# A change to a kernel

A Trainium2 kernel in raw Bass. Each change is traced through the code before it is run; then its result is given, and at the end why.

## The inputs

From the reference program:

~~~python
D_MODEL = 2048
BATCH = 1
SEQ = 256
DEPTH = 2
S5_WIDTH = D_MODEL // 4
S5_GROUP = 16
S5_GROUPS = S5_WIDTH // S5_GROUP
S5_STATE = 64
HEAD_DIM = 64
ATTN_HEADS = 8
ATTN_KV_HEADS = 2
ATTN_WIDTH = ATTN_HEADS * HEAD_DIM
IDX_HEADS = 4
IDX_DIM = 64
TOPK_MAX = 256
Q_BLOCK = 128
SSD_WIDTH = D_MODEL // 2
SSD_HEAD_DIM = 64
SSD_HEADS = SSD_WIDTH // SSD_HEAD_DIM
SSD_GROUPS = 2
SSD_STATE = 128
SSD_CONV = 4
SSD_CHUNK = 128
SSD_XBC = SSD_WIDTH + 2 * SSD_GROUPS * SSD_STATE
MEM_LEN = 256
MEM_HEADS = 4
MEM_WIDTH = MEM_HEADS * HEAD_DIM
N_BRANCH = 4
ROPE_THETA = 500000.0
ROPE_DIM = HEAD_DIM // 4
DEEPNORM_ALPHA = (2 * DEPTH) ** 0.25
DEEPNORM_BETA = (8 * DEPTH) ** -0.25
LN_EPS = 1e-5
RMS_EPS = 1e-5
IN_WIDTH = sum(w for _, w in SPLITS)
kernel_name = "hybrid_s5_dsa_ssd_deepnorm"
~~~

The reference program's inputs, by name, type and shape:

~~~text
x: float32 [1, 256, 2048]
mem: float32 [1, 256, 2048]
positions: int32 [1, 256]
w_in: float32 [2, 2048, 13908]
b_gate: float32 [2, 8192]
s5_lam_re: float32 [2, 32, 64]
s5_lam_im: float32 [2, 32, 64]
s5_log_dt: float32 [2, 32]
s5_b_re: float32 [2, 32, 64, 16]
s5_b_im: float32 [2, 32, 64, 16]
s5_c_re: float32 [2, 32, 16, 64]
s5_c_im: float32 [2, 32, 16, 64]
s5_d: float32 [2, 32, 16]
s5_w_glu: float32 [2, 512, 512]
s5_b_glu: float32 [2, 512]
ssd_conv_w: float32 [2, 4, 1536]
ssd_conv_b: float32 [2, 1536]
ssd_dt_bias: float32 [2, 16]
ssd_a_log: float32 [2, 16]
ssd_d: float32 [2, 16]
ssd_norm_g: float32 [2, 1024]
mem_w_kv: float32 [2, 2048, 512]
w_br_s5: float32 [2, 512, 2048]
w_br_attn: float32 [2, 512, 2048]
w_br_ssd: float32 [2, 1024, 2048]
w_br_mem: float32 [2, 256, 2048]
w_out: float32 [2, 2048, 2048]
ln_g: float32 [2, 2048]
ln_b: float32 [2, 2048]
~~~

## The kernel

This version passes the check below. Parts that the changes do not touch are left out, as marked.

~~~python
import math
from contextlib import ExitStack
import numpy as np
import concourse.bass as bass
from concourse import mybir
F32 = mybir.dt.float32
I32 = mybir.dt.int32
ALU = mybir.AluOpType
ACT = mybir.ActivationFunctionType
AX = mybir.AxisListType
P = 128
D = 2048
SEQ = 256
DEPTH = 2
KT = D // P
MT = SEQ // P
BANK = 512
S5W, G5, H5, P5 = 512, 32, 16, 64
PAIRS = G5 // 2
Q5 = 4
C5 = SEQ // Q5
HD = 64
AH, AKV, IH = 8, 2, 4
TOPK = 64
SSDW, SSDH, SSDN, SSDG = 1024, 16, 128, 2
XBC = SSDW + 2 * SSDG * SSDN
XT = XBC // P
CONV = 4
MEMH = 4
NB = 4
ROPE = 16
THETA = 500000.0
ALPHA = (2 * DEPTH) ** 0.25
LN_EPS = 1e-5
RMS_EPS = 1e-5
IDX_SCALE = (IH ** -0.5) * (HD ** -0.5)
ATT_SCALE = HD ** -0.5
MASKED = -1e30
TAKEN = -3e38
GELU_C = math.sqrt(2.0 / math.pi)
ROUND = 12582912.0
TWO_PI = (6.28125, 0.0019340515136718750, 1.2556659146e-06)
PI_LO = 3.1415925
UNIT = KT * P
KB = (S5W + AH * HD + SSDW + MEMH * HD) // P
SLOT = KB * P
NSLOT = 3
ROPED = AH + AKV + IH + 1
C_V = ROPED * HD
C_IW = C_V + AKV * HD
C_DT = C_IW + IH
TOKW = C_DT + SSDH
SMALL = TOKW - 2 * BANK
PARAMS = (('lre', PAIRS), ('lim', PAIRS), ('ldt', PAIRS), ('bre', PAIRS * H5), ('bim', PAIRS * H5),
          ('cre', PAIRS * H5), ('cim', PAIRS * H5), ('dsk', PAIRS), ('bglu', S5W // P), ('cw', XT * CONV),
          ('cb', XT), ('dtb', SSDH), ('alog', SSDH), ('dh', SSDH), ('ng', SSDW // P), ('bg', KT * NB))
PW = sum(n for _, n in PARAMS)
PO = {}
_o = 0
for _n, _w in PARAMS:
    PO[_n] = (_o, _o + _w)
    _o += _w
STREAM = ([('u5', i) for i in range(4)] + [('small', 0)] + [('xbc', i) for i in range(XT)]
          + [('tok', i) for i in range(8)] + [('z5', i) for i in range(4)] + [('glu', 0)]
          + [('zssd', i) for i in range(8)] + [('zatt', i) for i in range(4)]
          + [('qmem', i) for i in range(2)] + [('kmem', i) for i in range(2)] + [('zmem', i) for i in range(2)]
          + [('vmem', i) for i in range(2)])
for _d in range(KT):
# ... lines 69 to 72 left out
AT = {u: n for n, u in enumerate(STREAM)}
WIDTH = {'small': KT * SMALL, 'branch': SLOT}
def build(nc, x, x_t, mem_t, pos, w, par, ln_g, ln_b, out):
    ctx = ExitStack()
    with ctx:
        def sb(name, shape, dt=F32):
            return ctx.enter_context(nc.sbuf_tensor(name, shape, dt))
        sems = []
        def sem(name):
            s = ctx.enter_context(nc.semaphore(name))
            sems.append(s)
            return s
# ... lines 85 to 99 left out
        U = sb("U", [P, PAIRS, C5])
        wide = sb("wide", [P, 2 * D])
        W5 = wide[:, :].rearrange("p (r g n) -> p r g n", r=2, g=PAIRS)
# ... lines 103 to 106 left out
        GD = sb("GD", [P, 2, PAIRS, Q5 + 1, 2 * H5])
        BD = sb("BD", [P, 2, PAIRS, 2 * H5])
        ST = sb("ST", [P, C5 + 1, 2, PAIRS])
        y5 = sb("y5", [P, 4, SEQ])
        z5 = sb("z5", [P, 4, SEQ])
        sflat = ST[:, 1:C5 + 1, :, :].rearrange("p c r g -> p (c r g)")
        K5 = sflat[0:32, :]
        zssd = sflat.rearrange("p (m n) -> p m n", m=MT)
# ... lines 115 to 119 left out
        tok = sb("tok", [P, MT, TOKW])
# ... lines 121 to 123 left out
        LG = gflat[:, 0:2 * BANK].rearrange("p (a n) -> p a n", a=2)
# ... lines 125 to 131 left out
        xb = sb("xb", [P, XT, SEQ + CONV - 1])
        xflat = xb[:, :, :].rearrange("p f t -> p (f t)")
        zatt = xflat[:, 0:1024].rearrange("p (f t) -> p f t", f=4)
# ... lines 135 to 150 left out
        tg = sb("tg", [P, 2, NB, SEQ])
# ... lines 152 to 156 left out
        gp = [ctx.enter_context(nc.psum_tensor(f"gp{i}", [P, BANK], F32)) for i in range(4)]
        sp = [ctx.enter_context(nc.psum_tensor(f"sp{i}", [P, BANK], F32)) for i in range(4)]
# ... lines 159 to 177 left out
        def pv(name, rows=P):
            a, b = PO[name]
            return prm[0:rows, a:b]
        def after(eng, s):
            n = [0]
            def link(ins, also=None):
                n[0] += 1
                ins.then_inc(s, 1)
                eng.wait_ge(s, n[0])
            return link
        def signals(eng, step):
            count = {}
            def tell(ins, s):
                count[s.num] = count.get(s.num, 0) + 1
                ins.then_inc(s, 1)
                eng.wait_ge(s, count[s.num])
            return (lambda ins: tell(ins, step)), tell
        def wrap_angle(v, link, src, dst, t, quarter):
            link(v.tensor_scalar(t, src, 1.0 / (2 * math.pi), quarter, ALU.mult, ALU.add))
            link(v.tensor_scalar(t, t, ROUND, None, ALU.add))
            link(v.tensor_scalar(t, t, -ROUND, None, ALU.add))
            link(v.scalar_tensor_tensor(dst, t, -TWO_PI[0], src, ALU.mult, ALU.add))
            for part in TWO_PI[1:]:
                link(v.scalar_tensor_tensor(dst, t, -part, dst, ALU.mult, ALU.add))
            if quarter:
                link(v.tensor_scalar(dst, dst, quarter * 2 * math.pi, PI_LO, ALU.add, ALU.min))
            else:
                link(v.tensor_scalar(dst, dst, PI_LO, None, ALU.min))
            return v.tensor_scalar(dst, dst, -PI_LO, None, ALU.max)
        with nc.Block() as block:
            @block.sync
            def _(s):
                s.dma_start(posi[:], pos).then_inc(c_in, 16)
                s.dma_start(xT[:], x_t).then_inc(x_in, 16)
                s.dma_start(out, x).then_inc(xout, 16)
                s.wait_ge(x_in, 16)
                s.wait_ge(xout, 16)
# ... lines 215 to 249 left out
            def _(a):
                a.wait_ge(c_arg, 1)
                a.activation(cs[:], cs[:], ACT.Sin).then_inc(c_out, 1)
                a.wait_ge(c_out, 1)
# ... lines 254 to 256 left out
        JOBS = ([('u5', i, 1) for i in range(4)] + [('small', 0, 2)] + [('xbc', i, 1) for i in range(XT)]
# ... lines 258 to 261 left out
        START = {}
# ... lines 263 to 266 left out
        NPROJ = nbank
        LAST = {('small', 0): AT['small', 0], ('tok', 0): AT['tok', 3], ('tok', 1): AT['tok', 7],
                ('zssd', 0): AT['zssd', 3], ('zssd', 1): AT['zssd', 7], ('vmem', 0): AT['vmem', 1]}
        BATCH = ([(True, 0, [(2 * j, 0), (2 * j + 1, 0), (2 * j, 1), (2 * j + 1, 1)]) for j in range(2)]
                 + [(True, 1, [(j, 0), (j, 1)]) for j in range(4)]
                 + [(False, qb, [(j, 0), (j, 1)]) for qb in range(MT) for j in range(2)])
        NSPARSE = sum(sparse for sparse, _, _ in BATCH)
        KOF = [(0, 4), (4, 8), (8, 16), (16, 18)]
        def keys_of(b):
            sparse, qb, _ = BATCH[b]
            return P if sparse and qb == 0 else SEQ
        def steps(c):
            return slice(CONV - 1 + c * P, CONV - 1 + (c + 1) * P)
        dt, da, acs, eacs, dec = (dts[:, i] for i in range(5))
        xdd = mg[:, :, :].rearrange("p a n -> p (a n)")
        with nc.Fori(0, DEPTH) as layer:
            with nc.Block() as block:
# ... lines 284 to 324 left out
                def _(t):
                    def unit(kind, i=0):
                        n = AT[kind, i]
                        t.wait_ge(slot_full[n % NSLOT], 16 * (n // NSLOT + 1))
                        return ring[:, n % NSLOT, :]
                    def bank_free(n):
                        if n >= 4:
                            t.wait_ge(taken, n - 3)
                    def proj_t(kind, i, moving=xT):
                        b = START[kind, i]
                        wt = unit(kind, i)
                        bank_free(b)
                        for k in range(KT):
                            mm = t.matmul(gp[b % 4][:, 0:SEQ], wt[:, k * P:(k + 1) * P], moving[:, k, :],
                                          start=k == 0, stop=k == KT - 1)
                        mm.then_inc(units_done, 1)
                    def proj_m(kind, i, n, cols, src=xT, then=lambda j: None):
                        b = START[kind, i]
                        per = KT // n
                        bank_free(b + 1)
                        for j in range(n):
                            wt = unit(kind, i * n + j)
                            for m in range(MT):
                                for k in range(per):
                                    kk = j * per + k
                                    mm = t.matmul(gp[(b + m) % 4][:, 0:cols], src[:, kk, m * P:(m + 1) * P],
                                                  wt[:, k * cols:(k + 1) * cols], start=kk == 0, stop=kk == KT - 1)
                            mm.then_inc(units_done, 1)
                            then(j)
                    def four(out_bank, tiles, done):
                        for j, tile in enumerate(tiles):
                            mm = t.transpose(out_bank[:, j * P:(j + 1) * P], tile, ident[:])
                        mm.then_inc(done, 1)
                    for i in range(4):
                        proj_t('u5', i)
                    proj_m('small', 0, 1, SMALL)
                    t.wait_ge(v5_ready, 1)
                    for r in range(2):
                        for q in range(4):
                            if r:
                                t.wait_ge(w5_out, q + 1)
                            four(sp[q], [V5[:, r, gi * P:(gi + 1) * P] for gi in range(4 * q, 4 * q + 4)], w5_ps)
                    t.wait_ge(g5_ready, 1)
                    for q in range(4):
                        t.wait_ge(w5_out, 5 + q)
                        for j in range(4):
                            gi = 4 * q + j
                            for r in range(2):
                                mm = t.matmul(sp[q][0:32, j * P:(j + 1) * P], BD[:, r, gi, :],
                                              GD[:, r, gi, 0:Q5, :].rearrange("p j h -> p (j h)"),
                                              start=r == 0, stop=r == 1)
                        mm.then_inc(k5_ps, 1)
                    for i in range(0, 6):
                        proj_t('xbc', i)
                    t.wait_ge(taken, 4)
                    t.wait_ge(k5_out, 4)
                    for q in range(4):
# ... lines 382 to 399 left out
                            mm = t.matmul(sp[1][:, n * P:(n + 1) * P], xb[:, 8 + g, steps(c)],
                                          xb[:, 10 + g, steps(c)], start=True, stop=True)
                    mm.then_inc(cb_ps, 1)
                    for n in range(5):
                        if n >= 2:
                            t.wait_ge(xs_out, n - 1)
                        four(sp[2 + n % 2], [xb[:, 4 * (n % 2) + j, steps(n // 2)] for j in range(4)] if n < 4 else
                             [xb[:, 8 + g, steps(0)] for g in range(SSDG)], xs_ps)
                    for i in range(4):
                        proj_t('z5', i)
                    t.wait_ge(scan_done, 1)
                    t.wait_ge(t5_out, 1)
                    t.wait_ge(xs_out, 5)
# ... lines 413 to 418 left out
                                mm = t.matmul(o, GD[:, r, gi, 1:Q5 + 1, :].rearrange("p j h -> p (j h)"),
                                              ST[:, 0:C5, r, gi], start=False, stop=r == 1)
                        mm.then_inc(y5_ps, 1)
                    t.wait_ge(rope_done, 1)
                    t.wait_ge(cb_out, 1)
                    t.wait_ge(acs_arg, 1)
                    for n in range(4):
                        m, h = n // 2, n % 2
                        if n >= 2:
                            t.wait_ge(qk_out, n - 1)
                        four(sp[n % 2], [tok[:, m, f * P:(f + 1) * P] if f < 7 else
                                         ik2[:, m].rearrange("p a e -> p (a e)")
                                         for f in range(4 * h, 4 * h + 4)], qk_ps)
                    t.wait_ge(gelu_done, 1)
                    wt = unit('glu')
                    t.wait_ge(y5_out, 2)
                    for j in range(4):
                        for k in range(4):
                            mm = t.matmul(sp[2 + j // 2][:, (j % 2) * SEQ:(j % 2 + 1) * SEQ],
                                          wt[:, k * BANK + j * P:k * BANK + (j + 1) * P], y5[:, k, :],
                                          start=k == 0, stop=k == 3)
                    mm.then_inc(units_done, 1)
                    t.wait_ge(qk_out, 4)
                    for qb in range(MT):
                        nk = (qb + 1) * P
                        if qb:
                            t.wait_ge(ix_out, 1)
                        for h in range(IH):
                            r = slice(HD * (h % 2), HD * (h % 2 + 1))
                            mm = t.matmul(sp[h % 2][:, (h // 2) * SEQ:(h // 2) * SEQ + nk],
                                          qkT[r, 5 + h // 2, qb * P:(qb + 1) * P], qkT[r, 7, 0:nk],
                                          start=True, stop=True)
                        mm.then_inc(ix_ps, 1)
                    def diag(n):
                        c, rd = n // 4, n % 4
                        t.wait_ge(m_done, n + 1)
                        if n == 4:
                            t.wait_ge(yd_out, 2)
                        for j in range(4):
                            h = 4 * rd + j
                            mm = t.matmul(sp[2 + h // 8][:, (h % 8) * HD:(h % 8 + 1) * HD],
                                          seg[:, n % 2, j * P:(j + 1) * P], xdt[:, c, h * HD:(h + 1) * HD],
                                          start=True, stop=True)
                        mm.then_inc(yd_ps, 1)
                    def ssd_round(n):
                        if n:
                            t.wait_ge(seg_done, n)
                        else:
                            t.wait_ge(ix_out, 2)
                            t.wait_ge(st_out, 2)
                        for j in range(4):
                            h = 4 * (n % 4) + j
                            mm = t.matmul(sp[0][:, j * P:(j + 1) * P], da[:, n // 4, h:h + 1].to_broadcast([P, P]),
                                          tri[:], start=True, stop=True)
                        mm.then_inc(ab_ps, 1)
                        if n:
                            diag(n - 1)
                    def carried(g):
                        if g:
                            t.wait_ge(yo_out, 1)
                        t.matmul(sp[1][:], xb[:, 10 + g, steps(1)], prev[:, g * BANK:(g + 1) * BANK],
                                 start=True, stop=True).then_inc(yo_ps, 1)
                    def state():
                        t.wait_ge(xdt_done, 1)
                        t.wait_ge(xs_out, 5)
                        t.wait_ge(glu_t, 4)
                        for g in range(SSDG):
                            t.matmul(sp[2 + g][:], Bt[:, g, :], xdd[:, g * BANK:(g + 1) * BANK], start=True,
                                     stop=True).then_inc(st_ps, 1)
                    proj_m('zssd', 0, 4, BANK, then=lambda j: state() if j == 0 else ssd_round(j - 2) if j > 1 else None)
                    proj_m('zssd', 1, 4, BANK, then=lambda j: ssd_round(j + 2))
                    proj_t('zatt', 0)
                    ssd_round(6)
                    proj_t('zatt', 1)
                    ssd_round(7)
                    proj_t('zatt', 2)
                    carried(0)
                    diag(7)
                    proj_t('zatt', 3)
                    carried(1)
                    for i in range(2):
                        proj_t('qmem', i)
                    def logits(b):
                        sparse, qb, heads = BATCH[b]
                        nk = keys_of(b)
                        if b:
                            t.wait_ge(lg_out, b)
                        for n, (f, half) in enumerate(heads):
                            r = slice(HD * half, HD * (half + 1))
                            q = (qkT if sparse else qmT)[r, f, qb * P:(qb + 1) * P]
                            k = qkT[r, 4, 0:nk] if sparse else kmT[r, f, 0:nk]
                            c = (n % (len(heads) // 2)) * nk
                            mm = t.matmul(sp[half][:, c:c + nk], q, k, start=True, stop=True)
                        mm.then_inc(lg_ps, 1)
# ... lines 513 to 541 left out
                    def ys_turn(m):
                        t.wait_ge(ys_done, m + 1)
                        for q in range(2):
                            if m:
                                t.wait_ge(ys_out, q + 1)
                            four(sp[2 + q], [xs[:, m, (4 * q + j) * P:(4 * q + j + 1) * P] for j in range(4)], ys_ps)
# ... lines 548 to 558 left out
                    def branch(d):
                        pair = 2 * (d % 2)
                        wt = unit('branch', d)
                        if d >= 2:
                            t.wait_ge(mg_done, d - 1)
                        elif d == 0:
                            t.wait_ge(s5_done, 1)
                            t.wait_ge(ys_out, 4)
                        for b, (lo, hi) in enumerate(KOF):
                            for k in range(lo, hi):
                                mm = t.matmul(sp[pair + b // 2][:, (b % 2) * SEQ:(b % 2 + 1) * SEQ],
                                              wt[:, k * P:(k + 1) * P], yT[:, k, :], start=k == lo, stop=k == hi - 1)
                        mm.then_inc(units_done, 1)
                    for d in range(KT):
                        pair = 2 * ((d + 1) % 2)
                        for b in range(NB):
                            wt = unit('gate', NB * d + b)
                            if d < 2 and b == 0:
                                t.wait_ge(taken, NPROJ - 2 + 2 * d)
                            if b == 0 and d >= 2:
                                t.wait_ge(gate_t, NB * (d - 1))
                            for k in range(KT):
                                mm = t.matmul(gp[pair + b // 2][:, (b % 2) * SEQ:(b % 2 + 1) * SEQ],
                                              wt[:, k * P:(k + 1) * P], xT[:, k, :], start=k == 0, stop=k == KT - 1)
                            mm.then_inc(units_done, 1)
                            n = NSPARSE + NB * d + b
                            if n <= len(BATCH):
# ... lines 586 to 591 left out
                            continue
                        for dd in ([0, 1] if d == 1 else [d]):
                            branch(dd)
                    t.wait_ge(mg_done, KT)
                    t.wait_ge(gate_t, NB * KT)
                    for c in range(4):
                        for j in range(4):
                            wt = unit('out', 4 * c + j)
                            for m in range(MT):
                                if j == 0 and c >= 2:
                                    t.wait_ge(res_done, 2 * (c - 2) + m + 1)
                                for k in range(4):
                                    kk = 4 * j + k
                                    mm = t.matmul(gp[2 * ((c + 1) % 2) + m][:], merged[:, kk, m * P:(m + 1) * P],
                                                  wt[:, k * BANK:(k + 1) * BANK], start=kk == 0, stop=kk == KT - 1)
                            mm.then_inc(units_done, 1)
                    for n in range(8):
                        m, q = n // 4, n % 4
# ... lines 610 to 614 left out
                def _(a):
                    def done(kind, i=0):
                        a.wait_ge(units_done, LAST.get((kind, i), AT[kind, 0] + i) + 1)
                        return START[kind, i]
                    def copy(o, i, **k):
                        return a.activation(o, i, ACT.Copy, **k)
                    a.wait_ge(par_in, 16)
# ... lines 622 to 626 left out
                    for i in range(4):
                        b = done('u5', i)
                        for pr in range(4):
                            src = gp[b % 4][32 * pr:32 * pr + 32, 0:SEQ].rearrange("p (c q) -> p q c", q=Q5)
                            for q in range(Q5):
                                ins = copy(U[32 * q:32 * q + 32, 4 * i + pr, :], src[:, q, :])
                        ins.then_inc(taken, 1)
                    b = done('small')
                    for m in range(MT):
                        copy(tok[:, m, 2 * BANK:TOKW], gp[(b + m) % 4][:, 0:SMALL]).then_inc(taken, 1)
                    a.wait_ge(dt_arg, 1)
                    a.activation(dts[:, 6], dts[:, 6], ACT.Exp).then_inc(dt_exp, 1)
                    for n in range(8):
                        a.wait_ge(w5_ps, n + 1)
                        copy(W5[:, n // 4, 4 * (n % 4):4 * (n % 4) + 4, :],
                             sp[n % 4][:].rearrange("p (g n) -> p g n", g=4)).then_inc(w5_out, 1)
                    for q in range(4):
                        a.wait_ge(k5_ps, q + 1)
                        copy(K5[:, q * BANK:(q + 1) * BANK], sp[q][0:32, :]).then_inc(k5_out, 1)
                    a.wait_ge(dt_u, 1)
                    a.activation(dts[:, 8], dts[:, 7], ACT.Ln).then_inc(dt_ln, 1)
                    a.wait_ge(k5_diag, 1)
                    k5v = K5.rearrange("p (g n) -> p g n", g=PAIRS)
                    for s in range(Q5):
                        ins = copy(T5[32 * s:32 * s + 32, :, 32 * s:P], k5v[:, :, 0:P - 32 * s])
                    ins.then_inc(t5_out, 1)
                    def xbc_evac(i):
                        b = done('xbc', i)
                        copy(xb[:, i, CONV - 1:], gp[b % 4][:, 0:SEQ]).then_inc(taken, 1)
                    def xbc_tanh(i):
                        a.wait_ge(conv_done, i + 1)
                        if i >= 2:
                            a.wait_ge(xbc_done, i - 1)
                        a.activation(th[:, i % 2], cv[:, i % 2], ACT.Tanh).then_inc(conv_t, 1)
                    for i in range(6):
                        xbc_evac(i)
                        if i:
                            xbc_tanh(i - 1)
                    a.wait_ge(t5_out, 1)
                    for q in range(4):
                        r, half = q % 2, q // 2
# ... lines 668 to 674 left out
                    for i in range(2):
                        b = done('tok', i)
                        for m in range(MT):
                            copy(tok[:, m, i * BANK:(i + 1) * BANK], gp[(b + m) % 4][:]).then_inc(taken, 1)
                    a.wait_ge(acs_out, 1)
                    a.activation(eacs, acs, ACT.Exp)
                    a.wait_ge(acs_arg, 1)
                    a.activation(dec[:, 0], dec[:, 0], ACT.Exp).then_inc(acs_exp, 1)
                    for n in range(5):
                        a.wait_ge(xs_ps, n + 1)
                        bank = sp[2 + n % 2]
                        (copy(xs[:, n // 2, (n % 2) * BANK:(n % 2 + 1) * BANK], bank[:]) if n < 4 else
                         copy(Bt[:].rearrange("p g n -> p (g n)"), bank[:, 0:SSDG * P])).then_inc(xs_out, 1)
                    def z_evac(bank, cols, dst, th_dst):
                        copy(dst, bank[:, 0:cols])
                        a.activation(th_dst, bank[:, 0:cols], ACT.Tanh, scale=0.5).then_inc(taken, 1)
                    for i in range(4):
                        b = done('z5', i)
                        z_evac(gp[b % 4], SEQ, z5[:, i, :], tg[:, 0, i, :])
                    for n in range(4):
                        a.wait_ge(qk_ps, n + 1)
                        m, h = n // 2, n % 2
                        copy(qkT[:, 4 * h:4 * h + 4, m * P:(m + 1) * P],
                             sp[n % 2][:].rearrange("p (f t) -> p f t", f=4)).then_inc(qk_out, 1)
                    a.wait_ge(gelu_arg, 1)
                    a.activation(LG.rearrange("p a n -> p (a n)"), LG.rearrange("p a n -> p (a n)"), ACT.Tanh,
                                 scale=GELU_C).then_inc(gelu_t, 1)
                    a.wait_ge(units_done, AT['glu', 0] + 1)
                    a.wait_ge(half_done, 1)
                    for j in range(4):
                        a.activation(pT[:, j // 2, (j % 2) * SEQ:(j % 2 + 1) * SEQ],
                                     sp[2 + j // 2][:, (j % 2) * SEQ:(j % 2 + 1) * SEQ], ACT.Tanh, scale=0.5,
                                     bias=bgh[:, KT * NB + j:KT * NB + j + 1]).then_inc(glu_t, 1)
                    for g in range(SSDG):
                        a.wait_ge(st_ps, g + 1)
                        copy(prev[:, g * BANK:(g + 1) * BANK], sp[2 + g][:]).then_inc(st_out, 1)
                    a.wait_ge(z_done, 1)
                    tgf = tg[:].rearrange("p a b n -> p (a b n)").rearrange("p (m n) -> p m n", m=MT)
                    def seg_act(n):
                        a.wait_ge(seg_done, n + 1)
                        a.activation(seg[:, n % 2], seg[:, n % 2], ACT.Exp).then_inc(seg_exp, 1)
                    def zssd_evac(i):
                        b = done('zssd', i)
                        for m in range(MT):
                            z_evac(gp[(b + m) % 4], BANK, zssd[:, m, i * BANK:(i + 1) * BANK],
                                   tgf[:, m, i * BANK:(i + 1) * BANK])
                    def zatt_evac(i):
                        b = done('zatt', i)
                        z_evac(gp[b % 4], SEQ, zatt[:, i, :], tg[:, 0, i, :])
                    seg_act(0)
                    zssd_evac(0)
                    for n in range(1, 5):
                        seg_act(n)
                    zssd_evac(1)
                    seg_act(5)
                    a.wait_ge(z_done, 2)
                    zatt_evac(0)
                    seg_act(6)
                    zatt_evac(1)
                    seg_act(7)
                    zatt_evac(2)
                    zatt_evac(3)
                    for i in range(2):
                        b = done('qmem', i)
                        copy(qmT[:, i, :], gp[b % 4][:, 0:SEQ]).then_inc(taken, 1)
                    def softmax(b):
                        nh, nk = len(BATCH[b][2]), keys_of(b)
                        a.wait_ge(lg_out, b + 1)
                        for n in range(nh):
                            v = LG[:, b % 2, n * nk:(n + 1) * nk]
                            ins = a.activation(v, v, ACT.Exp, bias=smx[:, 0, b % 2, n:n + 1],
                                               accum_out=smx[:, 1, b % 2, n:n + 1])
                        ins.then_inc(lg_exp, 1)
                    def turned(b):
                        a.wait_ge(pt_ps, b + 1)
                        if b >= 2:
                            a.wait_ge(o_ps, b - 1)
                        copy(pT[:, b % 2], sp[2][:]).then_inc(pt_out, 1)
                    def gate_tanh(d, b):
                        for b in (b, b + 1):
                            a.wait_ge(units_done, AT['gate', NB * d + (b | 1)] + 1)
                            a.activation(tg[:, d % 2, b, :], gp[2 * ((d + 1) % 2) + b // 2][:, (b % 2) * SEQ:(b % 2 + 1) * SEQ],
                                         ACT.Tanh, scale=0.5,
                                         bias=bgh[:, NB * d + b:NB * d + b + 1]).then_inc(gate_t, 1)
                    ng = pv('ng')
                    def ys_evac(m):
                        for q in range(2):
                            a.wait_ge(ys_ps, 2 * m + q + 1)
                            for j in range(4):
                                f = 4 * q + j
                                ins = copy(yT[:, 8 + f, m * P:(m + 1) * P], sp[2 + q][:, j * P:(j + 1) * P],
                                           scale=ng[:, f:f + 1])
                            ins.then_inc(ys_out, 1)
# ... lines 768 to 801 left out
                def _(v):
# ... lines 803 to 866 left out
                        def pw(k):
                            return pw5[:, k, :, 0:Q5][:, :, ::-1].unsqueeze(3).to_broadcast([P, PAIRS, Q5, 2 * H5])
                        def bd(k):
                            return BD[:, k].unsqueeze(2).to_broadcast([P, PAIRS, Q5, 2 * H5])
# ... lines 871 to 920 left out
                    def conv(i):
                        v.wait_ge(taken, START['xbc', i] + 1)
                        c = cv[:, i % 2]
                        wc = wconv[:, CONV * i:CONV * (i + 1)]
                        link(ts(c, xb[:, i, 0:SEQ], wc[:, 0:1], wconv[:, XT * CONV + i:XT * CONV + i + 1],
                                ALU.mult, ALU.add))
                        for j in range(1, CONV):
                            ins = stt(c, xb[:, i, j:j + SEQ], wc[:, j:j + 1], c, ALU.mult, ALU.add)
                            if j < CONV - 1:
                                link(ins)
                        tell(ins, conv_done)
                    def silu(i):
                        v.wait_ge(conv_t, i + 1)
                        tell(stt(xb[:, i, CONV - 1:], th[:, i % 2], 1.0, cv[:, i % 2], ALU.add,
                            ALU.mult), xbc_done)
# ... lines 936 to 1020 left out
                    tell(stt(yT[:, 0:4, :].rearrange("p a t -> p (a t)"), yf, 0.25, zf, ALU.mult,
                        ALU.mult), s5_done)
                    def seg_arg(n):
                        c, rd = n // 4, n % 4
                        sg = seg[:, n % 2].rearrange("p (h l) -> p h l", h=4)
                        if n >= 2:
                            v.wait_ge(yd_ps, n - 1)
                        v.wait_ge(ab_ps, n + 1)
                        link(tt(sg, sp[0][:].rearrange("p (h l) -> p h l", h=4),
                                acs[:, c, 4 * rd:4 * rd + 4].unsqueeze(2).to_broadcast([P, 4, P]), ALU.subtract))
                        tell(tt(sg, sg, maskT[:].unsqueeze(1).to_broadcast([P, 4, P]), ALU.add), seg_done)
                    def seg_mul(n):
                        c, rd = n // 4, n % 4
                        sg = seg[:, n % 2].rearrange("p (h l) -> p h l", h=4)
                        v.wait_ge(seg_exp, n + 1)
                        tell(tt(sg, sg, cbT[:, c, rd // 2].unsqueeze(1).to_broadcast([P, 4, P]), ALU.mult), m_done)
                    def y_in(c):
                        v.wait_ge(yd_ps, 4 * (c + 1))
                        for b in range(2):
                            d = xs[:, c, b * BANK:(b + 1) * BANK]
                            tell(tt(d, d, sp[2 + b][:], ALU.add), yd_out)
                    for n in range(8):
                        seg_arg(n)
                        if n:
                            seg_mul(n - 1)
                        if n == 4:
                            y_in(0)
                        if n == 5:
                            v.wait_ge(taken, START['zssd', 1] + 2)
                            zsf = zssd.rearrange("p m n -> p (m n)")
                            tell(stt(zsf, tg[:].rearrange("p a b n -> p (a b n)"), 1.0, zsf, ALU.add, ALU.mult),
# ... lines 1052 to 1099 left out
                    def normed(b):
                        nk, nh = keys_of(b), len(BATCH[b][2])
                        v.wait_ge(lg_exp, b + 1)
                        link(v.reciprocal(smx[:, 2, b % 2, 0:nh], smx[:, 1, b % 2, 0:nh]))
                        lg = LG[:, b % 2].rearrange("p (h k) -> p h k", h=nh)
                        tell(tt(lg, lg, smx[:, 2, b % 2, 0:nh].unsqueeze(2).to_broadcast([P, nh, nk]),
                           ALU.mult), p_done)
                    def gated(b):
                        sparse, qb, heads = BATCH[b]
                        v.wait_ge(o_ps, b + 1)
                        f, n = heads[0][0], len(heads) // 2
                        z = (zatt if sparse else zmem)[:, f:f + n, qb * P:(qb + 1) * P]
                        k = KOF[1 if sparse else 3][0]
                        tell(stt(yT[:, k + f:k + f + n, qb * P:(qb + 1) * P], sp[3][:, 0:n * P].rearrange("p (f t) -> p f t", f=n),
                            0.5, z, ALU.mult, ALU.mult), o_out)
# ... lines 1115 to 1156 left out
def kernel(**inputs):
# ... lines 1158 to 1169 left out
    def t_units(m):
        n = m.shape[2] // P
        return m.reshape(DEPTH, KT, P, n, P).transpose(0, 3, 2, 1, 4).reshape(DEPTH, n, P, KT * P)
    def m_units(m, cols, per):
        k, n = m.shape[1] // P, m.shape[2] // cols
        u = m.reshape(DEPTH, k // per, per, P, n, cols).transpose(0, 4, 1, 3, 2, 5)
        return u.reshape(DEPTH, n * (k // per), P, per * cols)
# ... lines 1177 to 1191 left out
    def state(m):
        rest = m.shape[3:]
        m = m.reshape((DEPTH, PAIRS, 2, P5) + rest)
        return np.moveaxis(m, 1, 3).reshape(DEPTH, P, -1)
    def rows(m):
        return np.broadcast_to(m[:, None, :], (DEPTH, P, m.shape[1]))
    def per_feature(m):
        return m.reshape(DEPTH, -1, P).transpose(0, 2, 1)
    dsk = a['s5_d'].reshape(DEPTH, PAIRS, 2 * H5).transpose(0, 2, 1)
    parts = {
# ... lines 1202 to 1205 left out
        'dsk': np.tile(dsk, (1, 4, 1)), 'bglu': per_feature(a['s5_b_glu']),
# ... lines 1207 to 1212 left out
    def t_tokens(m):
        return m[0].T.reshape(KT, P, SEQ).transpose(1, 0, 2)
# ... lines 1215 to 1222 left out
    ap = {k: nc.dram_tensor(k, v.shape, mybir.dt.from_np(v.dtype), kind="ExternalInput").ap()
          for k, v in arrays.items()}
    out = nc.dram_tensor("out", (SEQ, D), F32, kind="ExternalOutput").ap()
# ... lines 1226 to 1230 left out
~~~

## The check

Each version is built for the chip and then run in the instruction-level simulator with its race detector on. The run must end, and the outputs must be finite and agree with the reference within bounds. A version can fail by a data race, a semaphore race, a deadlock, NaN or inf, wrong values, a read of memory that it has not written, or a refusal by the build. The simulator fills memory that was never written with NaN and refuses most reads of bytes that still belong to an earlier tile.

## Change 1, to the kernel above

~~~diff
--- before.py
+++ after.py
@@ -61,8 +61,8 @@
     PO[_n] = (_o, _o + _w)
     _o += _w
 STREAM = ([('u5', i) for i in range(4)] + [('small', 0)] + [('xbc', i) for i in range(XT)]
-          + [('tok', i) for i in range(8)] + [('z5', i) for i in range(4)] + [('glu', 0)]
-          + [('zssd', i) for i in range(8)] + [('zatt', i) for i in range(4)]
+          + [('tok', i) for i in range(8)] + [('z5', i) for i in range(4)]
+          + [('zssd', 0), ('glu', 0)] + [('zssd', i) for i in range(1, 8)] + [('zatt', i) for i in range(4)]
           + [('qmem', i) for i in range(2)] + [('kmem', i) for i in range(2)] + [('zmem', i) for i in range(2)]
           + [('vmem', i) for i in range(2)])
 for _d in range(KT):
@@ -357,13 +357,15 @@
                         mm.then_inc(done, 1)
                     for i in range(4):
                         proj_t('u5', i)
-                    proj_m('small', 0, 1, SMALL)
                     t.wait_ge(v5_ready, 1)
                     for r in range(2):
                         for q in range(4):
                             if r:
                                 t.wait_ge(w5_out, q + 1)
                             four(sp[q], [V5[:, r, gi * P:(gi + 1) * P] for gi in range(4 * q, 4 * q + 4)], w5_ps)
+                        if r == 0:
+                            proj_m('small', 0, 1, SMALL)
+                    proj_t('xbc', 0)
                     t.wait_ge(g5_ready, 1)
                     for q in range(4):
                         t.wait_ge(w5_out, 5 + q)
@@ -374,7 +376,7 @@
                                               GD[:, r, gi, 0:Q5, :].rearrange("p j h -> p (j h)"),
                                               start=r == 0, stop=r == 1)
                         mm.then_inc(k5_ps, 1)
-                    for i in range(0, 6):
+                    for i in range(1, 6):
                         proj_t('xbc', i)
                     t.wait_ge(taken, 4)
                     t.wait_ge(k5_out, 4)
@@ -400,13 +402,19 @@
                             mm = t.matmul(sp[1][:, n * P:(n + 1) * P], xb[:, 8 + g, steps(c)],
                                           xb[:, 10 + g, steps(c)], start=True, stop=True)
                     mm.then_inc(cb_ps, 1)
-                    for n in range(5):
+                    def xs_turn(n):
                         if n >= 2:
                             t.wait_ge(xs_out, n - 1)
                         four(sp[2 + n % 2], [xb[:, 4 * (n % 2) + j, steps(n // 2)] for j in range(4)] if n < 4 else
                              [xb[:, 8 + g, steps(0)] for g in range(SSDG)], xs_ps)
-                    for i in range(4):
-                        proj_t('z5', i)
+                    xs_turn(0)
+                    xs_turn(1)
+                    proj_t('z5', 0)
+                    xs_turn(2)
+                    xs_turn(3)
+                    proj_t('z5', 1)
+                    xs_turn(4)
+                    proj_t('z5', 2)
                     t.wait_ge(scan_done, 1)
                     t.wait_ge(t5_out, 1)
                     t.wait_ge(xs_out, 5)
@@ -419,30 +427,35 @@
                                 mm = t.matmul(o, GD[:, r, gi, 1:Q5 + 1, :].rearrange("p j h -> p (j h)"),
                                               ST[:, 0:C5, r, gi], start=False, stop=r == 1)
                         mm.then_inc(y5_ps, 1)
+                    proj_t('z5', 3)
                     t.wait_ge(rope_done, 1)
                     t.wait_ge(cb_out, 1)
                     t.wait_ge(acs_arg, 1)
-                    for n in range(4):
+                    def qk_turn(n):
                         m, h = n // 2, n % 2
                         if n >= 2:
                             t.wait_ge(qk_out, n - 1)
                         four(sp[n % 2], [tok[:, m, f * P:(f + 1) * P] if f < 7 else
                                          ik2[:, m].rearrange("p a e -> p (a e)")
                                          for f in range(4 * h, 4 * h + 4)], qk_ps)
-                    t.wait_ge(gelu_done, 1)
-                    wt = unit('glu')
-                    t.wait_ge(y5_out, 2)
-                    for j in range(4):
-                        for k in range(4):
-                            mm = t.matmul(sp[2 + j // 2][:, (j % 2) * SEQ:(j % 2 + 1) * SEQ],
-                                          wt[:, k * BANK + j * P:k * BANK + (j + 1) * P], y5[:, k, :],
-                                          start=k == 0, stop=k == 3)
-                    mm.then_inc(units_done, 1)
-                    t.wait_ge(qk_out, 4)
-                    for qb in range(MT):
+                    qk_turn(0)
+                    qk_turn(1)
+                    def glu():
+                        t.wait_ge(gelu_done, 1)
+                        wt = unit('glu')
+                        t.wait_ge(y5_out, 2)
+                        for j in range(4):
+                            for k in range(4):
+                                mm = t.matmul(sp[2 + j // 2][:, (j % 2) * SEQ:(j % 2 + 1) * SEQ],
+                                              wt[:, k * BANK + j * P:k * BANK + (j + 1) * P], y5[:, k, :],
+                                              start=k == 0, stop=k == 3)
+                        mm.then_inc(units_done, 1)
+                    def index(qb):
                         nk = (qb + 1) * P
                         if qb:
                             t.wait_ge(ix_out, 1)
+                        else:
+                            t.wait_ge(qk_out, 4)
                         for h in range(IH):
                             r = slice(HD * (h % 2), HD * (h % 2 + 1))
                             mm = t.matmul(sp[h % 2][:, (h // 2) * SEQ:(h // 2) * SEQ + nk],
@@ -485,19 +498,28 @@
                         for g in range(SSDG):
                             t.matmul(sp[2 + g][:], Bt[:, g, :], xdd[:, g * BANK:(g + 1) * BANK], start=True,
                                      stop=True).then_inc(st_ps, 1)
-                    proj_m('zssd', 0, 4, BANK, then=lambda j: state() if j == 0 else ssd_round(j - 2) if j > 1 else None)
-                    proj_m('zssd', 1, 4, BANK, then=lambda j: ssd_round(j + 2))
-                    proj_t('zatt', 0)
-                    ssd_round(6)
-                    proj_t('zatt', 1)
-                    ssd_round(7)
-                    proj_t('zatt', 2)
+                    def meanwhile(j):
+                        if j == 0:
+                            qk_turn(2)
+                            qk_turn(3)
+                            glu()
+                            index(0)
+                        elif j == 1:
+                            index(1)
+                            state()
+                        elif j == 3:
+                            ssd_round(0)
+                    proj_m('zssd', 0, 4, BANK, then=meanwhile)
+                    proj_m('zssd', 1, 4, BANK, then=lambda j: ssd_round(j + 1))
+                    for i in range(3):
+                        proj_t('zatt', i)
+                        ssd_round(5 + i)
+                    proj_t('zatt', 3)
                     carried(0)
                     diag(7)
-                    proj_t('zatt', 3)
+                    proj_t('qmem', 0)
                     carried(1)
-                    for i in range(2):
-                        proj_t('qmem', i)
+                    proj_t('qmem', 1)
                     def logits(b):
                         sparse, qb, heads = BATCH[b]
                         nk = keys_of(b)
@@ -592,12 +614,16 @@
                             continue
                         for dd in ([0, 1] if d == 1 else [d]):
                             branch(dd)
-                    t.wait_ge(mg_done, KT)
-                    t.wait_ge(gate_t, NB * KT)
                     for c in range(4):
                         for j in range(4):
+                            if c == 0:
+                                t.wait_ge(mg_done, 4 * j + 4)
+                                if j == 0:
+                                    t.wait_ge(gate_t, NB * (KT - 1))
                             wt = unit('out', 4 * c + j)
                             for m in range(MT):
+                                if j == 0 and c == 1:
+                                    t.wait_ge(gate_t, NB * KT)
                                 if j == 0 and c >= 2:
                                     t.wait_ge(res_done, 2 * (c - 2) + m + 1)
                                 for k in range(4):
@@ -631,15 +657,22 @@
                             for q in range(Q5):
                                 ins = copy(U[32 * q:32 * q + 32, 4 * i + pr, :], src[:, q, :])
                         ins.then_inc(taken, 1)
+                    def w5_evac(r):
+                        for q in range(4):
+                            a.wait_ge(w5_ps, 4 * r + q + 1)
+                            copy(W5[:, r, 4 * q:4 * q + 4, :],
+                                 sp[q][:].rearrange("p (g n) -> p g n", g=4)).then_inc(w5_out, 1)
+                    w5_evac(0)
                     b = done('small')
                     for m in range(MT):
                         copy(tok[:, m, 2 * BANK:TOKW], gp[(b + m) % 4][:, 0:SMALL]).then_inc(taken, 1)
                     a.wait_ge(dt_arg, 1)
                     a.activation(dts[:, 6], dts[:, 6], ACT.Exp).then_inc(dt_exp, 1)
-                    for n in range(8):
-                        a.wait_ge(w5_ps, n + 1)
-                        copy(W5[:, n // 4, 4 * (n % 4):4 * (n % 4) + 4, :],
-                             sp[n % 4][:].rearrange("p (g n) -> p g n", g=4)).then_inc(w5_out, 1)
+                    def xbc_evac(i):
+                        b = done('xbc', i)
+                        copy(xb[:, i, CONV - 1:], gp[b % 4][:, 0:SEQ]).then_inc(taken, 1)
+                    w5_evac(1)
+                    xbc_evac(0)
                     for q in range(4):
                         a.wait_ge(k5_ps, q + 1)
                         copy(K5[:, q * BANK:(q + 1) * BANK], sp[q][0:32, :]).then_inc(k5_out, 1)
@@ -650,18 +683,14 @@
                     for s in range(Q5):
                         ins = copy(T5[32 * s:32 * s + 32, :, 32 * s:P], k5v[:, :, 0:P - 32 * s])
                     ins.then_inc(t5_out, 1)
-                    def xbc_evac(i):
-                        b = done('xbc', i)
-                        copy(xb[:, i, CONV - 1:], gp[b % 4][:, 0:SEQ]).then_inc(taken, 1)
                     def xbc_tanh(i):
                         a.wait_ge(conv_done, i + 1)
                         if i >= 2:
                             a.wait_ge(xbc_done, i - 1)
                         a.activation(th[:, i % 2], cv[:, i % 2], ACT.Tanh).then_inc(conv_t, 1)
-                    for i in range(6):
+                    for i in range(1, 6):
                         xbc_evac(i)
-                        if i:
-                            xbc_tanh(i - 1)
+                        xbc_tanh(i - 1)
                     a.wait_ge(t5_out, 1)
                     for q in range(4):
                         r, half = q % 2, q // 2
@@ -680,25 +709,32 @@
                     a.activation(eacs, acs, ACT.Exp)
                     a.wait_ge(acs_arg, 1)
                     a.activation(dec[:, 0], dec[:, 0], ACT.Exp).then_inc(acs_exp, 1)
+                    def z_evac(bank, cols, dst, th_dst):
+                        copy(dst, bank[:, 0:cols])
+                        a.activation(th_dst, bank[:, 0:cols], ACT.Tanh, scale=0.5).then_inc(taken, 1)
                     for n in range(5):
                         a.wait_ge(xs_ps, n + 1)
                         bank = sp[2 + n % 2]
                         (copy(xs[:, n // 2, (n % 2) * BANK:(n % 2 + 1) * BANK], bank[:]) if n < 4 else
                          copy(Bt[:].rearrange("p g n -> p (g n)"), bank[:, 0:SSDG * P])).then_inc(xs_out, 1)
-                    def z_evac(bank, cols, dst, th_dst):
-                        copy(dst, bank[:, 0:cols])
-                        a.activation(th_dst, bank[:, 0:cols], ACT.Tanh, scale=0.5).then_inc(taken, 1)
-                    for i in range(4):
+                        if n % 2:
+                            b = done('z5', n // 2)
+                            z_evac(gp[b % 4], SEQ, z5[:, n // 2, :], tg[:, 0, n // 2, :])
+                    for i in range(2, 4):
                         b = done('z5', i)
                         z_evac(gp[b % 4], SEQ, z5[:, i, :], tg[:, 0, i, :])
-                    for n in range(4):
+                    def qk_evac(n):
                         a.wait_ge(qk_ps, n + 1)
                         m, h = n // 2, n % 2
                         copy(qkT[:, 4 * h:4 * h + 4, m * P:(m + 1) * P],
                              sp[n % 2][:].rearrange("p (f t) -> p f t", f=4)).then_inc(qk_out, 1)
+                    qk_evac(0)
+                    qk_evac(1)
                     a.wait_ge(gelu_arg, 1)
                     a.activation(LG.rearrange("p a n -> p (a n)"), LG.rearrange("p a n -> p (a n)"), ACT.Tanh,
                                  scale=GELU_C).then_inc(gelu_t, 1)
+                    qk_evac(2)
+                    qk_evac(3)
                     a.wait_ge(units_done, AT['glu', 0] + 1)
                     a.wait_ge(half_done, 1)
                     for j in range(4):
@@ -721,19 +757,16 @@
                     def zatt_evac(i):
                         b = done('zatt', i)
                         z_evac(gp[b % 4], SEQ, zatt[:, i, :], tg[:, 0, i, :])
-                    seg_act(0)
                     zssd_evac(0)
-                    for n in range(1, 5):
+                    for n in range(4):
                         seg_act(n)
                     zssd_evac(1)
-                    seg_act(5)
+                    seg_act(4)
                     a.wait_ge(z_done, 2)
-                    zatt_evac(0)
-                    seg_act(6)
-                    zatt_evac(1)
-                    seg_act(7)
-                    zatt_evac(2)
-                    zatt_evac(3)
+                    for i in range(4):
+                        zatt_evac(i)
+                        if i < 3:
+                            seg_act(5 + i)
                     for i in range(2):
                         b = done('qmem', i)
                         copy(qmT[:, i, :], gp[b % 4][:, 0:SEQ]).then_inc(taken, 1)
@@ -1040,12 +1073,11 @@
                             d = xs[:, c, b * BANK:(b + 1) * BANK]
                             tell(tt(d, d, sp[2 + b][:], ALU.add), yd_out)
                     for n in range(8):
-                        seg_arg(n)
                         if n:
                             seg_mul(n - 1)
+                        seg_arg(n)
                         if n == 4:
                             y_in(0)
-                        if n == 5:
                             v.wait_ge(taken, START['zssd', 1] + 2)
                             zsf = zssd.rearrange("p m n -> p (m n)")
                             tell(stt(zsf, tg[:].rearrange("p a b n -> p (a b n)"), 1.0, zsf, ALU.add, ALU.mult),
~~~

### Trace

1. Hunks in order.
- `STREAM`: `('glu', 0)` moves behind `('zssd', 0)`. This touches ring slots and `AT`.
- PE start: `small` goes between the two `V5` transpose passes (gp banks, `taken`), and `xbc` 0 goes ahead of `g5_ready`.
- PE middle: the five `xs` turns interleave with `z5` 0 to 2 (sp[2], sp[3], `xs_ps`, `xs_out`); `z5` 3 follows the y5 matmuls.
- `qk_turn`, `glu` and `index` become functions. Turns 2 and 3, `glu`, both `index` calls, `state` and round 0 go into `meanwhile`.
- SSD rounds 1 to 4 follow the units of `zssd` 1, and 5 to 7 follow `zatt` 0 to 2. `qmem` 0 precedes `carried(1)`.
- Output projection: the `mg_done` and `gate_t` waits are split.
- ACT: `w5_evac`, `xbc_evac(0)`, z5, qk, seg, zssd and zatt orders follow suit.
- Vector: `seg_mul(n - 1)` precedes `seg_arg(n)`, and the zssd product moves from n == 5 to n == 4.

2. Ring numbering. u5 is 0-3, small 4, xbc 5-16, tok 17-24, z5 25-28, zssd 0 is 29, glu 30, zssd 1-7 are 31-37, zatt starts at 38. PE consumes zssd 0, then `glu()` inside `meanwhile(0)`, then zssd 1: the same order. `mm.then_inc(units_done, 1)` comes before `then(j)`, so counts reach 30 for zssd 0 and 31 for glu. ACT waits on `AT['glu', 0] + 1` = 31, which matches. `LAST['zssd', 0]` = `AT['zssd', 3]` = 33, so the wait is for 34, correct.

3. Does interleaving `glu` break the open zssd accumulation? zssd 0 has START 26 (u5 0-3, small 4-5, xbc 6-17, tok 18-21, z5 22-25), thus gp[2] and gp[3]. All inserted matmuls write sp banks. The Trainium skill's PSUM page confines a first-matmul clear to its own bank, so the partial sums survive.

4. Start of the layer. PE: u5, `v5_ready`, r=0 transposes (`w5_ps` 4), small with `bank_free(5)` needing taken 2. ACT: u5 (taken 4), `w5_evac(0)`, small (taken 6), `dt_arg`, Exp, `w5_evac(1)` waiting on 5 to 8. r=1 needs `w5_out` 1 to 4, given before small is awaited. No printed cycle. One dependency is new: small now waits behind `v5_ready`. Would the vector engine require small before telling `v5_ready`? That order is in lines left out, and is not guessed.

5. xbc 0 uses START 6, gp[2], needing taken 3. ACT evacuates it after `w5_evac(1)`, making taken 7. The next gp[2] writer is START 10, waiting for taken 7. `conv(0)` waits for 7 too. `w5_out` 8 is already posted when ACT waits for xbc 0. The k5 copies follow xbc 0 on ACT, and PE issues xbc 0 before k5. Any alias of xb row 0 with early scratch lies in omitted declarations.

6. xs and z5. PE: xs 0, xs 1, z5 0, xs 2 (`xs_out` 1), xs 3 (`xs_out` 2), z5 1, xs 4 (`xs_out` 3), z5 2. ACT: xs 0, xs 1, z5 0, xs 2, xs 3, z5 1, xs 4, z5 2, z5 3. Each ACT wait has its PE producer issued without a later ACT event. z5 3 comes after `scan_done` and y5; ACT simply waits there. Its START 25 needs taken 22, posted by tok. Whether the vector wants z5 3 before `scan_done` is not visible.

7. qk and glu. PE issues turns 0 and 1, zssd unit 0 (`bank_free(27)`, taken 24 = z5 1), then turn 2 on `qk_out` 1 and turn 3 on 2. ACT posts both, then does the gelu tanh, then evacuates 2 and 3. PE's `gelu_done` wait follows turn 3, so turns never wait on gelu. `index(0)` waits for `qk_out` 4 before overwriting sp[0] and sp[1] and reading `qkT`. `glu` writes sp[2] and sp[3] only after `y5_out` 2. All the moved waits are still present: `rope_done`, `cb_out` and `acs_arg` precede turn 0.

8. `index(1)` waits for `ix_out` 1. `state()` keeps `xdt_done`, `xs_out` 5 and `glu_t` 4 before taking sp[2] and sp[3]. Round 0 waits for `ix_out` 2 and `st_out` 2. ACT now does `zssd_evac(0)` before `seg_act(0)`: it needs units_done 34, which PE posts before round 0, and `z_done` 1 is retained. No circle.

9. SSD loop by hand. Vector n=0: `ab_ps` 1, tells `seg_done` 1. n=1: `seg_mul(0)` on `seg_exp` 1 tells `m_done` 1; `seg_arg(1)` on `ab_ps` 2. PE round 1 needs only `seg_done` 1 before posting `ab_ps` 2, then diag(0) takes `m_done` 1. n=2: `yd_ps` 1 closes seg slot 0 reuse, and `ab_ps` 3 comes from round 2 on `seg_done` 2.

10. n=4 is the delicate trip. `seg_mul(3)` needs `seg_exp` 4, and ACT does acts 0 to 3 before `zssd_evac(1)`. Round 4, after zssd unit 7, waits for `seg_done` 4, posts `ab_ps` 5, then diag(3) on `m_done` 4 posts `yd_ps` 4. Vector does `seg_arg(4)`, then `y_in(0)` on `yd_ps` 4, then taken 30. Does taken 30 need a later vector event? ACT needs units_done 38, posted before round 4, and counts 26+2+2 = 30 before `seg_act(4)`. It does not. `z_done` 2 is then told and releases `zatt_evac(0)`, so `tg` is not overwritten early.

11. Tail: round 5 diag(4) waits `m_done` 5 and `yd_out` 2; vector n=5 posts `m_done` 5 without needing diag(4), and `seg_arg(5)` asks for `yd_ps` 4. Round 7 sits between zatt 2 and zatt 3, and ACT does `seg_act(7)` before `zatt_evac(3)`. zatt 3 (START 33) needs taken 30, available. qmem 0 (START 34) needs taken 31, from `zatt_evac(0)`.

12. qmem 0 may be copied to `qmT` while `carried(1)` reads `xb[:, 11]` and `prev`. `qmT`'s declaration is left out, so an overlap cannot be asserted. zatt covers words 0 to 1023 of xb, and row 10 starts at 2590, so zatt itself is clear of `carried`.

13. Output. c=0 writes gp[2] and gp[3]; the last gates there are d=14, finished at `gate_t` 60 = `NB * (KT - 1)`. c=1 uses gp[0] and gp[1], used by d=15, and waits for 64. Unit j reads merged rows 4j to 4j+3 after `mg_done` 4j+4. All branches are issued before, so no cycle forms; c >= 2 retains `res_done`.

14. Weighing: the printed lines close the bank reuses and counts traced above. The riskiest new access is c=0 writing gp[2] before all gates are evacuated, closed by `t.wait_ge(gate_t, NB * (KT - 1))`. The remaining exposure is vector order in omitted lines around `v5_ready` and `scan_done`, which would show as a deadlock. The forecast is a pass.

Verdict before the run: it passes the check (chance of passing: 77 in 100).

### Result

The version passed the check.

## Why change 1 passed

A near version failed with a data race:

~~~text
PsumBankConflict: PSUM bank conflict (core 0): PE WRITE(gp2) and the earlier Activation READ(gp2) both use PSUM bank 2, partitions 0-31, and nothing orders them: the earlier instruction is Activation instruction #289 and engine PE is only synchronized with Activation instructions through #287.
Prior Instruction I-4835 : ACT Activation wait:S[units_done]>=122 out=[dt.float32@tg_set+256:[[2048, 128], [1, 256]]] in=[dt.float32@gp2_set+256:[[512, 128], [1, 256]], dt.float32@bgh_set+57:[[68, 128], [1, 1]], 0.5, 0] func=ActivationFunctionType.Tanh  update:S[gate_t]++1
[cut]
~~~

From that version to this one:

~~~diff
--- before.py
+++ after.py
@@ -619,4 +619,6 @@
                             if c == 0:
                                 t.wait_ge(mg_done, 4 * j + 4)
+                                if j == 0:
+                                    t.wait_ge(gate_t, NB * (KT - 1))
                             wt = unit('out', 4 * c + j)
                             for m in range(MT):
~~~

The easiest place to break is the first output matmul. With `c == 0` it writes `gp[2 * ((c + 1) % 2) + m]`, so gp[2] and gp[3], where gates d = 14 were accumulated. `branch(d)` itself increments `units_done`; the lines that post `mg_done` are left out. `t.wait_ge(mg_done, 4 * j + 4)` asks for only 4 at j = 0, which says nothing about d = 14. Without the two added lines, the last printed gate wait on PE is `NB * (d - 1)` = 56 at d = 15, and that covers gates only up to d = 13.

The near version's message names the reader: an ACT Tanh on gp2, columns from 256, bias `bgh_set+57`. Since 57 = 4 * 14 + 1, it is d = 14, b = 1, whose increment makes `gate_t` 58. PE was synchronized through #287 and the read is #289. #287 is likely the 56th gate tanh.

`t.wait_ge(gate_t, NB * (KT - 1))` asks for 60, all gates of d = 14, before gp[2] or gp[3] is written. Gates d = 15 sit in gp[0] and gp[1], and `t.wait_ge(gate_t, NB * KT)` guards them at c = 1.

The deciding rule, that two engines on one bank and quadrant must be ordered, comes from the message. The Trainium skill's PSUM page agrees that a TensorE write meeting a ScalarE read there raises `PSUM_COLLISION`. Chip behaviour of either version: not run.

The trace in hindsight. The forecast was right. Step 13 decided it: c = 0 takes gp[2] and gp[3], d = 14 finishes at 60, d = 15 at 64. Step 14 named that access and that wait as the riskiest, which the near run bears out.

The recount gives START 26 for `zssd` 0, taken 30 at n = 4, units_done 31, 34 and 38, and row 10 of `xb` at word 2590.

Steps 4, 5, 6 and 12 left doubts on omitted lines: the order around `v5_ready`, aliases of `xb` row 0, the order around `scan_done`, and the place of `qmT`. The pass settles them for the simulator: no deadlock and no race was reported.

To carry over. When a wait for all of an earlier phase is split so that the next phase can start sooner, find for each PSUM bank the last reader on another engine and check that the wait on that reader's own semaphore reaches its count before the first write; a progress count of another semaphore does not cover it unless it is shown to come after that read.
